# A change to a kernel

A Trainium2 kernel in raw Bass. Each change is traced through the code before it is run; then its result is given, and at the end why.

## The inputs

From the reference program:

~~~python
D_MODEL = 1024
BATCH = 1
SEQ = 256
DEPTH = 2
CHUNK = 64
WINDOW = 128
WINDOW_CHUNKS = WINDOW // CHUNK
EPS = 1e-6
NEG_INF = -1e30
N_Q_HEADS = 8
N_KV_HEADS = 2
HEAD_DIM = 64
ATTN_WIDTH = N_Q_HEADS * HEAD_DIM
KV_WIDTH = N_KV_HEADS * HEAD_DIM
GLA_HEADS = 4
GLA_WIDTH = D_MODEL - ATTN_WIDTH
GLA_HEAD_V = GLA_WIDTH // GLA_HEADS
GLA_KEY_WIDTH = GLA_WIDTH // 2
GLA_HEAD_K = GLA_KEY_WIDTH // GLA_HEADS
GATE_RANK = 16
GATE_TAU = 16.0
D_FF = 2816
IN_COLS = ATTN_WIDTH + 2 * KV_WIDTH + 2 * GLA_KEY_WIDTH + GLA_WIDTH + GATE_RANK + GLA_WIDTH
kernel_name = "hymba_swa_sink_gla_macaron"
_drawn_inputs = setup_inputs
def setup_inputs(seed: int = 0) -> dict:
    key = jax.random.key(seed)
    ks = jax.random.split(key, 24)
    nrm = lambda k, shape, scale: jax.random.normal(k, shape, jnp.float32) * scale
    gain = lambda k, shape: 1.0 + 0.02 * jax.random.normal(k, shape, jnp.float32)
    L, D, F = DEPTH, D_MODEL, D_FF
    return {
        "x": jax.random.normal(ks[0], (BATCH, SEQ, D), jnp.float32),
        "ffn1_norm": gain(ks[1], (L, D)),
        "ffn1_w_gate": nrm(ks[2], (L, D, F), D ** -0.5),
        "ffn1_w_up": nrm(ks[3], (L, D, F), D ** -0.5),
        "ffn1_w_down": nrm(ks[4], (L, F, D), F ** -0.5),
        "mix_norm": gain(ks[5], (L, D)),
        "w_in": nrm(ks[6], (L, D, IN_COLS), D ** -0.5),
        "attn_sinks": nrm(ks[7], (L, N_Q_HEADS), 0.5),
        "attn_out_norm": gain(ks[8], (L, ATTN_WIDTH)),
        "gla_gate_up": nrm(ks[9], (L, GATE_RANK, GLA_KEY_WIDTH), GATE_RANK ** -0.5),
        "gla_gate_bias": nrm(ks[10], (L, GLA_KEY_WIDTH), 0.1),
        "gla_out_norm": gain(ks[11], (L, GLA_HEAD_V)),
        "w_out": nrm(ks[12], (L, D, D), D ** -0.5),
        "ffn2_norm": gain(ks[13], (L, D)),
        "ffn2_w_gate": nrm(ks[14], (L, D, F), D ** -0.5),
        "ffn2_w_up": nrm(ks[15], (L, D, F), D ** -0.5),
        "ffn2_w_down": nrm(ks[16], (L, F, D), F ** -0.5),
        "final_norm": gain(ks[17], (D,)),
    }
def setup_inputs(seed=0):
    import zlib
    import numpy as np
    out = dict(_drawn_inputs(seed))
    spreads = {}
    factors = {'ffn1_norm': 3.634,
     'attn_out_norm': 13.384,
     'gla_gate_bias': 2.728,
     'gla_out_norm': 20.429,
     'ffn2_norm': 6.114,
     'final_norm': 8.248,
     'attn_sinks': 4.845}
    for name, (base, spread) in spreads.items():
        noise = np.random.default_rng([zlib.crc32(name.encode()), seed]).standard_normal(out[name].shape)
        drawn = base * np.exp(spread * noise) if base else spread * noise
        out[name] = __import__('jax').numpy.asarray(drawn.astype(out[name].dtype))
    for name, factor in factors.items():
        out[name] = (out[name] * factor).astype(out[name].dtype)
    return out
~~~

## The kernel

This version passes the check below. Parts that the changes do not touch are left out, as marked.

~~~python
from contextlib import ExitStack
import concourse.bass as bass
from concourse import mybir
F32 = mybir.dt.float32
F32R = mybir.dt.float32r
I32 = mybir.dt.int32
ALU = mybir.AluOpType
ACT = mybir.ActivationFunctionType
AX = mybir.AxisListType
P = 128
SEQ = 256
D = 1024
DEPTH = 2
KT = D // P
TT = SEQ // P
FF = 2816
UC = 256
GROUPS = FF // UC
FT = UC // P
# ... lines 20 to 22 left out
HD = 64
GH = 4
# ... lines 25 to 28 left out
SLOT = KT * UC
WIDE = UC + RANK
# ... lines 31 to 40 left out
K_DIST, K_MASK, K_ID = 0, SEEN, SEEN + P
NCST = K_ID + P
FU = 3 * GROUPS
MU = 15
LU = 2 * FU + MU
FFN_TURN = (0, (FU + MU) // 3)
# ... lines 47 to 52 stand in the diff
PAIRED = [M_Q0, M_Q1, M_WO, M_WO + 1, M_WO + 2]
BLOCKS = ((1, 64, 192), (0, 256, 128))
ST = 1
WARM = 14
# ... lines 57 to 61 left out
def trunk(nc, xt, par_d, gain0_d, cst_d, fg, fu, fd, w_in, w_out, out):
    ctx = ExitStack()
    with ctx:
        def sb(name, shape, dt=F32):
            return ctx.enter_context(nc.sbuf_tensor(name, shape, dt))
        def sem(name):
            return ctx.enter_context(nc.semaphore(name))
        raw = sb("raw", [P, 3, KT * WIDE])
        whi = sb("whi", [P, 3, KT * WIDE], F32R)
        wlo = sb("wlo", [P, 3, KT * WIDE], F32R)
        resid = sb("resid", [P, KT, SEQ])
        rs_v = sb("rs_v", [P, 8])
        rs_t = sb("rs_t", [P, 8], I32)
        xhi = sb("xhi", [P, KT, SEQ], F32R)
        xlo = sb("xlo", [P, KT, SEQ], F32R)
        sq = sb("sq", [P, KT, SEQ])
        sqsum = sb("sqsum", [P, SEQ])
        sqsum_a = sb("sqsum_a", [P, SEQ])
        par = sb("par", [P, NPAR])
        gain0 = sb("gain0", [P, KT])
        cst = sb("cst", [P, NCST])
# ... lines 83 to 86 left out
        rs_y = sb("rs_y", [P, 8])
# ... lines 88 to 128 left out
        mixlo = [at_parts[:, 1, k, :] for k in range(4)] + [xlo[:, k, :] for k in range(4, KT)]
        ps = [ctx.enter_context(nc.psum_tensor(f"ps{i}", [P, 512], F32)) for i in range(8)]
        acc = [ps[4 + i][:, :].rearrange("p (m t) -> p m t", m=2) for i in range(4)]
        def tiles(bank):
            return ps[bank][:, :].rearrange("p (m t) -> p m t", m=2)
        def split_views(slot, width, halves):
            r, h, lo = raw[:, slot, 0:width], whi[:, slot, 0:width], wlo[:, slot, 0:width]
# ... lines 136 to 139 left out
        ident = cst[:, K_ID:K_ID + P]
        dist = cst[:, K_DIST:K_DIST + SEEN]
        mask = cst[:, K_MASK:K_MASK + P].bitcast(I32)
        loaded = [sem(f"loaded{i}") for i in range(3)]
# ... lines 144 to 151 stand in the diff
        s_set = sem("buffers_set")
        s_keep = sem("keep_set")
        table_in = sem("table_in")
        hi_done = sem("hi_done")
        lo_done = sem("lo_done")
        unit_done = sem("unit_done")
        acc_pair = sem("acc_pair")
        resid_up = sem("resid_up")
        xhi_done = sem("xhi_done")
        xlo_done = sem("xlo_done")
        sq_done = sem("sq_done")
        sum_step = sem("sum_step")
        r_copied = sem("r_copied")
        sqsum_done = sem("sqsum_done")
# ... lines 166 to 188 left out
        osq_done, oss_done, rG_ps = (
            sem(n) for n in ("osq_done", "oss_done", "rG_ps"))
        am_done, mhi_done, mlo_done = sem("am_done"), sem("mhi_done"), sem("mlo_done")
        scaled_done = sem("scaled_done")
# ... lines 193 to 198 stand in the diff
                sp.wait_ge(lo_done, 3 * turn + slot - 2)
                sp.sem_inc(waits_met, 1)
                dst = raw[:, slot, 0:width]
                if shape:
                    dst = dst.rearrange(*shape[0], **shape[1])
                sp.dma_start(dst, src).then_inc(loaded[slot], 16)
            by_k = (("p (k c) -> p k c",), dict(k=KT))
            by_f = (("p (k c) -> p k c",), dict(k=FT))
            def up_unit(w, l, g):
                return w[bass.ds(l, 1), :, bass.ds(g * UC, UC)].rearrange("a (k p) c -> p (a k) c", p=P)
            def down_unit(w, l, g):
                return w[bass.ds(l, 1), bass.ds(g * UC, UC), :].rearrange("a (k p) c -> p (a k) c", p=P)
            def group0(f, l, turn):
                load(0, turn, up_unit(fg[f], l, 0), SLOT, by_k)
                load(1, turn, up_unit(fu[f], l, 0), SLOT, by_k)
            def group(f, l, g, turn):
# ... lines 215 to 235 stand in the diff
                sp.dma_start(par[:, :], par_d[bass.ds(l, 1), :, :].rearrange("a p n -> p (a n)")).then_inc(s_par, 16)
                with sp.Fori(2, GROUPS) as g:
                    group(0, l, g, t0)
                load(2, t0 + GROUPS - 1, down_unit(fd[0], l, GROUPS - 1), SLOT, by_f)
                tm = t0 + MIX_TURN
                wi = w_in[bass.ds(l, 1), :, :].rearrange("a (k p) c -> p (a k) c", p=P)
                cols = {M_KV: C_K, M_V1: C_VG + UC, M_QG: C_QG, M_KG: C_KG, M_V0: C_VG,
                        M_R0: C_RG, M_R1: C_RG + UC}
                for i in range(MU):
                    if i in cols:
                        n = WIDTH[i] // KT
                        src, shape = wi[:, :, cols[i]:cols[i] + n], by_k
                    elif i in PAIRED:
# ... lines 249 to 257 left out
                        sp.wait_ge(lo_done, 3 * (tm + i // 3) + i % 3 - 2)
                        sp.sem_inc(waits_met, 1)
                        sp.dma_start(*halves[0]).then_inc(half_loaded[i % 3], 16)
                        sp.dma_start(*halves[1]).then_inc(loaded[i % 3], 16)
# ... lines 262 to 276 left out
            for m in range(KT // 2):
                sp.wait_ge(s_fin[m], 1)
                sp.dma_start(out[:, 2 * m:2 * m + 2, :], sq[:, 2 * m:2 * m + 2, :]).then_inc(s_out, 16)
            sp.wait_ge(s_out, 16 * (KT // 2))
        @block.tensor
        def _(pe):
            def three(o, w_hi, w_lo, x_hi, x_lo, start, stop):
                pe.matmul(o, w_hi, x_hi, start=start, stop=False, skip_group_check=True)
                pe.matmul(o, w_hi, x_lo, start=False, stop=False, skip_group_check=True)
                return pe.matmul(o, w_lo, x_hi, start=False, stop=stop, skip_group_check=True)
            def split_ready(slot, turn):
                pe.wait_ge(lo_done, 3 * turn + slot + 1)
            def weights(slot, k, per, a, n):
                return (whi[:, slot, k * per + a:k * per + a + n], wlo[:, slot, k * per + a:k * per + a + n])
            def up_tile(o, slot, ft):
                for k in range(KT):
                    w_hi, w_lo = weights(slot, k, UC, ft * P, P)
                    last = three(o, w_hi, w_lo, xhi[:, k, :], xlo[:, k, :], k == 0, k == KT - 1)
                return last
            def up(slot, turn, bank):
                split_ready(slot, turn)
                for ft in range(FT):
                    last = up_tile(tiles(bank)[:, ft, :], slot, ft)
                last.then_inc(unit_done, 1)
            def down(slot, turn, hb, first):
                split_ready(slot, turn)
                for ft in range(FT):
                    for m in range(KT):
                        w_hi, w_lo = weights(slot, ft, D, m * P, P)
                        last = three(acc[m // 2][:, m % 2, :], w_hi, w_lo, hhi[hb][:, ft, :], hlo[hb][:, ft, :],
                                     first and ft == 0 and m % 2 == 0, False)
                last.then_inc(unit_done, 1)
            def finish(slot, turn, per_k, x_hi, x_lo, pairs):
                split_ready(slot, turn)
                for m in range(KT):
                    for n, (h, lo) in enumerate(zip(x_hi, x_lo)):
                        w_hi, w_lo = weights(slot, n, per_k, m * P, P)
                        last = three(acc[m // 2][:, m % 2, :], w_hi, w_lo, h, lo, False, n == len(x_hi) - 1)
                    if m == KT - 1:
                        last.then_inc(unit_done, 1)
                    elif m % 2:
                        last.then_inc(acc_pair, 1)
            def square_sums(v):
                pe.wait_ge(sqsum_done, v + 1)
                for t in range(TT):
                    last = pe.matmul(ps[3][:, t:t + 1], sqsum[:, t * P:(t + 1) * P], ones[:, 0:1],
                                     start=True, stop=True, skip_group_check=True)
                last.then_inc(ss_done, 1)
# ... lines 325 to 332 stand in the diff
            def up_pairs(bank, slot, v):
                for p in range(KT // 2):
                    for ft in range(FT):
                        for k in (2 * p, 2 * p + 1):
                            if ft == 0:
                                pe.wait_ge(xlo_done, KT * v + k + 1)
                            w_hi, w_lo = weights(slot, k, UC, ft * P, P)
                            last = three(tiles(bank)[:, ft, :], w_hi, w_lo, xhi[:, k, :], xlo[:, k, :],
                                         k == 0 and ft == 0, k == KT - 1)
                last.then_inc(unit_done, 1)
# ... lines 343 to 394 stand in the diff
                split_ready(1, t)
                pe.wait_ge(resid_up, 4 * (v + 1))
                up_tile(tiles(7)[:, 0, :], 1, 0)
                square_sums(v)
                up_tile(tiles(7)[:, 1, :], 1, 1).then_inc(unit_done, 1)
            def ffn(f, l):
                t = l * TURNS + FFN_TURN[f]
# ... lines 402 to 416 stand in the diff
                else:
                    pe.wait_ge(resid_up, 4 * (3 * l + 1))
                down(1, t + 1, 0, True)
                with pe.Fori(2, GROUPS) as g:
                    pe.wait_ge(a_done, grp + g)
                    up(2, t + g - 1, 0)
                    pe.wait_ge(u_done, grp + g)
                    up(0, t + g, 1)
# ... lines 425 to 427 left out
                finish(2, t + GROUPS - 1, D, [hhi[1][:, i, :] for i in range(FT)],
                       [hlo[1][:, i, :] for i in range(FT)], True)
            def project(i, t, o, between=None):
                slot, turn = i % 3, t + i // 3
# ... lines 432 to 436 left out
                last.then_inc(unit_done, 1)
            def project_tokens(i, t, outs, between=None):
                slot, turn = i % 3, t + i // 3
                split_ready(slot, turn)
                per = WIDTH[i] // KT
                for tt in range(TT):
                    for k in range(KT):
                        w_hi, w_lo = weights(slot, k, per, 0, per)
# ... lines 445 to 448 left out
                last.then_inc(unit_done, 1)
            def scores(s, l):
                j, b, bank = s // 2, HD * (s % 2), 5 + s % 3
# ... lines 452 to 459 left out
            def turn_probs(s, l):
                bank = 5 + s % 3
# ... lines 462 to 469 left out
            def mix(l):
# ... lines 471 to 530 left out
                for j in range(4):
                    bank = (7, 5)[j // 2]
# ... lines 533 to 547 left out
                pe.sem_inc(waits_met, 1)
                for c in range(3):
                    if c == 1:
                        pe.wait_ge(A_ev, 2 * ev)
                        pe.sem_inc(waits_met, 1)
# ... lines 553 to 569 left out
                for h in range(GH):
                    j = h // 2
                    for tt in range(TT):
                        pe.matmul(o_tile(h)[:, tt * P:(tt + 1) * P], vg[:, tt, h * P:(h + 1) * P],
                                  AT[:, 4 * (h % 2) + 2 * j + tt, :],
                                  start=(h < 2 and tt == 0), stop=False, skip_group_check=True)
                spread([ps[3][:, 256:512]], 5 * l + 2, rs_y, TT).then_inc(rA_ps, 1)
                pe.wait_ge(st_done, 5 * ev)
                for j in range(2):
                    for c in range(1, NCH):
                        for h in (2 * j, 2 * j + 1):
                            b = DK * (h % 2)
                            last = pe.matmul(o_tile(h)[:, c * CHUNK:(c + 1) * CHUNK], Sta[b:b + DK, c - 1, j, :],
                                             qe[b:b + DK, j, c * CHUNK:(c + 1) * CHUNK],
                                             start=False, stop=True, skip_group_check=True)
                            if j == 1 and c == NCH - 1:
# ... lines 586 to 593 stand in the diff
                                             start=True, stop=True, skip_group_check=True)
                    last.then_inc(oss_done, 1)
                pe.wait_ge(rg_ev, 2 * l + 1)
                project(M_R1, t, tiles(0), gla_sums)
                pe.wait_ge(at_ev, 2 * ev)
                for i in range(M_WO, MU - 1):
                    slot, turn = i % 3, t + i // 3
                    split_ready(slot, turn)
# ... lines 602 to 606 left out
                    for n, k in enumerate(ks):
                        for m in range(KT):
                            w_hi, w_lo = weights(slot, n, D, m * P, P)
                            last = three(acc[m // 2][:, m % 2, :], w_hi, w_lo, mixhi[k], mixlo[k],
                                         k == 0 and m % 2 == 0, False)
                    last.then_inc(unit_done, 1)
                    if i == M_WO + 1:
                        pe.wait_ge(o_ev, 2 * ev)
                        spread([ps[1], ps[2]], 5 * l + 3, rs_y, 8).then_inc(rG_ps, 1)
                pe.wait_ge(mlo_done, 4 * ev)
                i, ks = MU - 1, WO_K[-1]
                finish(i % 3, t + i // 3, D, [mixhi[k] for k in ks], [mixlo[k] for k in ks], True)
            pe.sem_inc(unit_done, ST)
            pe.wait_ge(s_set, 1)
# ... lines 621 to 628 stand in the diff
                begin_ffn(3 * l + 2, l * TURNS + FFN_TURN[1])
                ffn(1, l)
                if l < DEPTH - 1:
                    begin_ffn(3 * (l + 1), (l + 1) * TURNS)
            for p in range(1, KT // 2):
# ... lines 634 to 640 stand in the diff
                                         start=m == 2 and t == 0, stop=m == KT - 1, skip_group_check=True)
            last.then_inc(ss_done, 1)
            spread_r(5 * DEPTH, rs_y)
        @block.scalar
        def _(act):
            def split_hi(slot, turn, width=SLOT, halves=False):
                act.wait_ge(loaded[slot], 16 * turn)
                act.wait_ge(unit_done, ST + 3 * turn + slot - 2)
                r, h, _ = split_views(slot, width, halves)
# ... lines 650 to 657 stand in the diff
                    act.wait_ge(resid_up, 4 * v + p + 1)
                    for m in (2 * p, 2 * p + 1):
                        nc.scalar.activation(xhi[:, m, :], resid[:, m, :], ACT.Copy,
                                             scale=gain[:, m:m + 1]).then_inc(xhi_done, 1)
            def squares():
                for half in range(2):
                    four = slice(4 * half, 4 * half + 4)
                    nc.scalar.activation(sq[:, four, :], resid[:, four, :], ACT.Square).then_inc(sq_done, 1)
# ... lines 666 to 668 left out
            def h_hi(hb, n, turn=None):
                act.wait_ge(h_done, n + 1)
                if turn is not None:
                    act.wait_ge(unit_done, ST + 3 * turn + 2)
                nc.scalar.activation(hhi[hb][:, :, :], h32[:, :, :], ACT.Copy).then_inc(hhi_done, 1)
            def ffn(f, l, after):
                t = l * TURNS + FFN_TURN[f]
# ... lines 676 to 682 stand in the diff
                with act.Fori(1, GROUPS - 1) as g:
                    split_hi(2, t + g)
                    silu(grp + g)
                    split_hi(0, t + g + 1)
                    h_hi(0, grp + g, t + g)
                    split_hi(1, t + g + 1)
                g = GROUPS - 1
                split_hi(2, t + g)
# ... lines 691 to 693 left out
            def mix(l):
# ... lines 695 to 701 left out
                def v_out(i, outs):
                    act.wait_ge(unit_done, ST + 3 * t + i + 1)
# ... lines 704 to 711 left out
                act.wait_ge(unit_done, ST + 3 * t + M_V1 + 1)
# ... lines 713 to 759 left out
                for b in range(2):
                    act.wait_ge(pv_ps, 2 * l + b + 1)
                    nc.scalar.copy(at32[:, 2 * b:2 * b + 2, :], tiles((7, 5)[b])).then_inc(at_ev, 1)
                    act.wait_ge(at_ev, 2 * l + b + 1)
                    nc.scalar.activation(sq[:, 2 * b:2 * b + 2, :], at32[:, 2 * b:2 * b + 2, :],
                                         ACT.Square).then_inc(asq_done, 1)
                def mixed_hi(dst, src):
                    nc.scalar.activation(dst, src, ACT.Copy).then_inc(mhi_done, 1)
# ... lines 768 to 773 left out
                for b in range(2):
                    act.wait_ge(o_ps, 2 * l + b + 1)
                    nc.scalar.copy(o32[:, b:4:2, :], tiles(1 + b)).then_inc(o_ev, 1)
                    act.wait_ge(o_ev, 2 * l + b + 1)
                    nc.scalar.activation(sq[:, 4 + b:8:2, :], o32[:, b:4:2, :],
                                         ACT.Square).then_inc(osq_done, 1)
# ... lines 780 to 782 left out
                split_mix(12)
                split_mix(13)
                for b in range(2):
# ... lines 786 to 791 stand in the diff
            for p in range(PIECES):
                act.wait_ge(s_x[p], 32)
# ... lines 794 to 805 stand in the diff
                    split_hi(0, t0 + MIX_TURN, WIDTH[0])
                    split_hi(1, t0 + MIX_TURN, WIDTH[1])
                    act.wait_ge(s_par, 16 * (l + 1))
# ... lines 809 to 811 left out
                t1 = t0 + FFN_TURN[1]
                split_hi(0, t1)
                split_hi(1, t1)
                gains(3 * l + 2, par[:, G_FFN2:G_FFN2 + KT])
                split_hi(2, t1)
                squares()
                def to_next():
                    if l < DEPTH - 1:
                        split_hi(0, t0 + TURNS)
# ... lines 821 to 826 left out
            for p in range(KT // 2):
                act.wait_ge(resid_up, 4 * v + p + 1)
                nc.scalar.activation(sq[:, 2 * p:2 * p + 2, :], resid[:, 2 * p:2 * p + 2, :],
                                     ACT.Square).then_inc(sq_done, 1)
            for m in range(KT):
                nc.scalar.activation(work[:, m, :], resid[:, m, :], ACT.Copy,
                                     scale=par[:, G_NEXT + m:G_NEXT + m + 1]).then_inc(scaled_done, 1)
        @block.vector
        def _(dve):
            def split_lo(slot, turn, width=SLOT, halves=False):
                dve.wait_ge(hi_done, 3 * turn + slot + 1)
                r, h, lo = split_views(slot, width, halves)
                nc.vector.tensor_tensor(lo, r, h.bitcast(F32), ALU.subtract).then_inc(lo_done, 1)
            def gain_lo(v, m, gain):
                dve.wait_ge(xhi_done, KT * v + m + 1)
                nc.vector.scalar_tensor_tensor(out=xlo[:, m, :], in0=resid[:, m, :], scalar=gain[:, m:m + 1],
                                               in1=xhi[:, m, :].bitcast(F32), op0=ALU.mult, op1=ALU.subtract
# ... lines 844 to 854 stand in the diff
                    if p < 3:
                        dve.wait_ge(acc_pair, 3 * (v - 1) + p + 1)
                    else:
                        dve.wait_ge(unit_done, ST + last_unit + 1)
                    x = resid[:, 2 * p:2 * p + 2, :]
                    nc.vector.scalar_tensor_tensor(out=x, in0=acc[p], scalar=scale, in1=x,
                                                   op0=ALU.mult, op1=ALU.add).then_inc(resid_up, 1)
# ... lines 862 to 867 left out
            def rsqrt(call, sums, n, count, y):
# ... lines 869 to 874 left out
                then(1, nc.vector.tensor_scalar(v, sums, 1.0 / count, EPS, ALU.mult, ALU.add))
                then(2, nc.vector.tensor_scalar(t, v.bitcast(I32), 1, None, ALU.logical_shift_right))
                then(3, nc.vector.tensor_scalar(y.bitcast(I32), t, -1.0, MAGIC, ALU.mult, ALU.add))
                for k in (4, 7, 10):
# ... lines 879 to 881 left out
                    then(k + 2, nc.vector.scalar_tensor_tensor(out=y, in0=a, scalar=1.5, in1=y,
                                                               op0=ALU.add, op1=ALU.mult))
            def norm_r(v, call, y):
                dve.wait_ge(ss_done, v + 1)
                rsqrt(call, ps[3][:, 0:TT], TT, D, y[:, 0:TT])
# ... lines 887 to 893 stand in the diff
                dve.wait_ge(sum_step, steps + 2)
                nc.vector.tensor_tensor(sqsum[:, :], sq[:, 0, :], sq[:, 1, :], ALU.add).then_inc(sqsum_done, 1)
            def norm_b(v):
                dve.wait_ge(rb_ps, v + 1)
                nc.vector.tensor_copy(rB[:, :], ps[3][:, 256:512]).then_inc(rb_done, 1)
            def r_tiles(n):
                return rB[:, :].unsqueeze(1).to_broadcast([P, n, SEQ])
            def gate_out(n, unit, bank=0):
                dve.wait_ge(unit_done, ST + unit + 1)
                nc.vector.tensor_tensor(a32[:, :, :], tiles(bank), r_tiles(2), ALU.mult).then_inc(a_done, 1)
            def up_out(n, unit, bank=1):
                dve.wait_ge(unit_done, ST + unit + 1)
                nc.vector.tensor_tensor(u32[:, :, :], tiles(bank), r_tiles(2), ALU.mult).then_inc(u_done, 1)
# ... lines 907 to 909 left out
            def h_lo(hb, n):
                dve.wait_ge(hhi_done, n + 1)
                nc.vector.tensor_tensor(hlo[hb][:, :, :], h32[:, :, :], hhi[hb][:, :, :].bitcast(F32),
                                        ALU.subtract).then_inc(hlo_done, 1)
            def ffn(f, l, v, after):
# ... lines 915 to 921 stand in the diff
                up_out(grp, 3 * t + 1, 7)
                split_lo(1, t + 1)
                h_lo(0, grp)
                with dve.Fori(1, GROUPS - 1) as g:
                    split_lo(2, t + g)
                    gate_out(grp + g, 3 * (t + g) - 1)
                    split_lo(0, t + g + 1)
                    up_out(grp + g, 3 * (t + g))
                    h_lo(0, grp + g)
                    split_lo(1, t + g + 1)
                g = GROUPS - 1
                split_lo(2, t + g)
# ... lines 934 to 937 left out
            def mix(l):
                t = l * TURNS + MIX_TURN
                v = 3 * l + 1
                ev = l + 1
                def split_mix(i):
# ... lines 943 to 949 stand in the diff
                norm_b(v)
                dve.wait_ge(rb_done, v + 1)
                done(M_KV)
                nc.vector.tensor_tensor(kv[:, :, :], tiles(0), r_tiles(2), ALU.mult).then_inc(kv_ev, 1)
# ... lines 954 to 956 left out
                def q_out(half, bank):
                    nc.vector.scalar_tensor_tensor(out=qT[:, 2 * half:2 * half + 2, :], in0=tiles(bank),
# ... lines 959 to 974 left out
                nc.vector.scalar_tensor_tensor(out=la[:, :, :], in0=z[:, :, :], scalar=0.0, in1=az[:, :, :],
                                               op0=ALU.min, op1=ALU.subtract).then_inc(la_done, 1)
                dve.wait_ge(la_done, ev)
                for j in range(2):
                    nc.vector.tensor_tensor_scan(bb[:, j, :], keep[:, :], la[:, j, :], 0.0,
                                                 ALU.mult, ALU.add).then_inc(b_done, 1)
# ... lines 981 to 1001 left out
                def normalised(half):
# ... lines 1003 to 1005 left out
                    nc.vector.tensor_tensor(Lt[:, h, :], L[:, h, :], es[:, h, :], ALU.add).then_inc(inv_step, 1)
# ... lines 1007 to 1025 left out
                nc.vector.tensor_tensor(kg[:, :, :], tiles(2), r_tiles(2), ALU.mult).then_inc(kg_ev, 1)
# ... lines 1027 to 1036 left out
                for b in range(2):
                    dve.wait_ge(A_ps, 2 * l + b + 1)
                    dve.sem_inc(waits_met, 1)
                    nc.vector.copy_predicated(AT[:, 4 * b:4 * b + 4, :], mask.unsqueeze(1).to_broadcast([P, 4, P]),
# ... lines 1041 to 1046 left out
                for c in (1, 2):
                    dve.wait_ge(st_done, 5 * l + 2 * c - 1)
                    for j in range(2):
                        new = upd[c][:, j, :]
                        last_token = (c + 1) * CHUNK - 1
                        nc.vector.scalar_tensor_tensor(out=Sta[:, c, j, :], in0=Sta[:, c - 1, j, :],
                                                       scalar=eb[:, j, last_token:last_token + 1], in1=new,
# ... lines 1054 to 1060 stand in the diff
                rsqrt(5 * l + 2, ps[3][:, 0:TT], TT, 512, rs_y[:, 0:TT])
                done(M_R0)
                nc.vector.tensor_tensor(sg[:, 0:2, :], tiles(0), r_tiles(2), ALU.mult).then_inc(rg_ev, 1)
                dve.wait_ge(rA_ps, ev)
# ... lines 1065 to 1071 left out
                def mixed_lo(b, dst, src, hi):
                    dve.wait_ge(mhi_done, 4 * l + b + 1)
                    nc.vector.tensor_tensor(dst, src, hi.bitcast(F32), ALU.subtract
                                            ).then_inc(mlo_done, 1)
                for b in range(2):
                    two = slice(2 * b, 2 * b + 2)
# ... lines 1078 to 1081 left out
                nc.vector.tensor_tensor(sg[:, 2:4, :], tiles(0), r_tiles(2), ALU.mult).then_inc(rg_ev, 1)
# ... lines 1083 to 1092 left out
                for b in range(2):
                    o = o32[:, 2 * b:2 * b + 2, :]
                    nc.vector.tensor_tensor(o, o, tiles(1 + b), ALU.mult).then_inc(am_done, 1)
                for b in range(2):
                    two = slice(4 + 2 * b, 6 + 2 * b)
                    mixed_lo(2 + b, xlo[:, two, :], o32[:, 2 * b:2 * b + 2, :], xhi[:, two, :])
# ... lines 1099 to 1106 left out
            dve.wait_ge(s_set, SETS)
            dve.wait_ge(s_gain0, 16)
            for p in range(PIECES):
# ... lines 1110 to 1122 stand in the diff
                t1 = t0 + FFN_TURN[1]
                def to_mixer():
                    split_lo(0, t0 + MIX_TURN, WIDTH[0])
                    dve.wait_ge(s_par, 16 * (l + 1))
                    residual(3 * l + 1, 3 * (t0 + MIX_TURN) - 1, 0.5, par[:, G_MIX:G_MIX + KT])
                    split_lo(1, t0 + MIX_TURN, WIDTH[1])
                def to_next():
                    if l < DEPTH - 1:
# ... lines 1131 to 1144 stand in the diff
            residual(v, 3 * DEPTH * TURNS - 1, 0.5, None)
            dve.wait_ge(ss_done, v + 1)
            rsqrt(5 * DEPTH, ps[3][:, 0:TT], TT, D, rs_y[:, 0:TT])
# ... lines 1148 to 1150 left out
            for p in range(KT // 2 - 1):
                nc.vector.tensor_tensor(sq[:, 2 * p:2 * p + 2, :], work[:, 2 * p:2 * p + 2, :],
                                        ps[3][:, 256:512].unsqueeze(1).to_broadcast([P, 2, SEQ]),
                                        ALU.mult).then_inc(s_fin[p], 1)
        @block.gpsimd
        def _(pool):
            def add(o, a, b):
# ... lines 1158 to 1164 stand in the diff
            pool.wait_ge(r_copied, 1)
            nc.gpsimd.tensor_tensor(sq[:, KT - 2:KT, :], work[:, KT - 2:KT, :],
                                    rB[:, :].unsqueeze(1).to_broadcast([P, 2, SEQ]), ALU.mult
                                    ).then_inc(s_fin[KT // 2 - 1], 1)
def _layouts(a):
    import numpy as np
    def tiles(g):
        return np.ascontiguousarray(g.reshape(-1, P).T)
    x = np.ascontiguousarray(a["x"][0].T.reshape(KT, P, SEQ).transpose(1, 0, 2))
    par = np.zeros((DEPTH, P, NPAR), np.float32)
    for l in range(DEPTH):
        par[l, :, G_MIX:G_MIX + KT] = tiles(a["mix_norm"][l])
        par[l, :, G_FFN2:G_FFN2 + KT] = tiles(a["ffn2_norm"][l])
        par[l, :, G_NEXT:G_NEXT + KT] = tiles(a["ffn1_norm"][l + 1] if l + 1 < DEPTH else a["final_norm"])
# ... lines 1179 to 1198 left out
def kernel(**inputs):
# ... lines 1200 to 1203 left out
    x, par, gain0 = _layouts(a)
    arrays = {"xt": x, "par": par, "gain0": gain0, "cst": _constants()}
    weights = ["ffn1_w_gate", "ffn2_w_gate", "ffn1_w_up", "ffn2_w_up", "ffn1_w_down", "ffn2_w_down", "w_in", "w_out"]
# ... lines 1207 to 1216 left out
~~~

## The check

Each version is built for the chip and then run in the instruction-level simulator with its race detector on. The run must end, and the outputs must be finite and agree with the reference within bounds. A version can fail by a data race, a semaphore race, a deadlock, NaN or inf, wrong values, a read of memory that it has not written, or a refusal by the build. The simulator fills memory that was never written with NaN and refuses most reads of bytes that still belong to an earlier tile.

## Change 1, to the kernel above

~~~diff
--- before.py
+++ after.py
@@ -47,6 +47,7 @@
 MIX_TURN = FU // 3
 TURNS = LU // 3
 PIECES = KT // 2
+QUEUED = 2
 WO_K = [(0,), (1,), (2, 3), (4,), (5,), (6, 7)]
 WIDTH = [SLOT, KT * WIDE] + [SLOT] * 7 + [D * len(ks) for ks in WO_K]
 (M_KV, M_V1, M_Q0, M_Q1, M_QG, M_KG, M_V0, M_R0, M_R1, M_WO) = range(10)
@@ -144,8 +145,9 @@
         waits_met = sem("waits_met")
         half_loaded = [sem(f"half_loaded{i}") for i in range(3)]
         s_x = [sem(f"x_loaded{p}") for p in range(KT // 2)]
-        s_piece = [[sem(f"piece{u}_{p}") if u else s_x[p] for p in range(PIECES)] for u in range(3)]
+        s_piece = [[sem(f"piece{u}_{p}") if u else s_x[p] for p in range(PIECES)] for u in range(4)]
         hi_piece, lo_piece = sem("hi_piece"), sem("lo_piece")
+        first_sq = sem("first_sq")
         s_gain0 = sem("gain0_loaded")
         s_par = sem("par_loaded")
         s_cst = sem("cst_loaded")
@@ -193,6 +195,11 @@
         s_fin = [sem(f"fin{p}") for p in range(KT // 2)]
         s_out = sem("stored")
         block = ctx.enter_context(nc.Block())
+        def first_piece(q, u, p):
+            w, c = ((fg[0], 0), (fu[0], 0), (fg[0], UC), (fu[0], UC))[u]
+            q.dma_start(raw[:, u % 3, 2 * p * UC:(2 * p + 2) * UC].rearrange("p (k c) -> p k c", k=2),
+                        w[0, 2 * p * P:(2 * p + 2) * P, c:c + UC].rearrange("(k p) c -> p k c", p=P)
+                        ).then_inc(s_piece[u][p], 16)
         @block.sync
         def _(sp):
             def load(slot, turn, src, width, shape):
@@ -215,21 +222,27 @@
                 load(2, turn + g - 1, up_unit(fg[f], l, g), SLOT, by_k)
                 load(0, turn + g, up_unit(fu[f], l, g), SLOT, by_k)
                 load(1, turn + g, down_unit(fd[f], l, g - 1), SLOT, by_f)
-            for u, (w, c) in enumerate(((fg[0], 0), (fu[0], 0), (fg[0], UC))):
-                pieces = w[0, :, c:c + UC].rearrange("(k p) c -> p k c", p=P)
-                for p in range(PIECES):
-                    two = slice(2 * p, 2 * p + 2)
-                    if u == 0:
-                        sp.dma_start(resid[:, two, :], xt[:, two, :]).then_inc(s_x[p], 16)
-                    if u == 0 and p == 0:
-                        sp.dma_start(gain0[:, :], gain0_d).then_inc(s_gain0, 16)
-                    sp.dma_start(raw[:, u, 0:SLOT].rearrange("p (k c) -> p k c", k=KT)[:, two, :],
-                                 pieces[:, two, :]).then_inc(s_piece[u][p], 16)
-                if u == 1:
-                    sp.dma_start(cst[:, :], cst_d).then_inc(s_cst, 16)
+            sp.dma_start(gain0[:, :], gain0_d).then_inc(s_gain0, 16)
+            for p in range(PIECES):
+                two = slice(2 * p, 2 * p + 2)
+                sp.dma_start(resid[:, two, :], xt[:, two, :]).then_inc(s_x[p], 16)
+                if p >= QUEUED:
+                    first_piece(sp, 0, p)
+                first_piece(sp, 1, p)
+                if p >= QUEUED:
+                    first_piece(sp, 2, p)
+            sp.dma_start(cst[:, :], cst_d).then_inc(s_cst, 16)
+            for p in range(PIECES):
+                if p < PIECES - 1:
+                    sp.wait_ge(lo_piece, 3 * p + 1)
+                else:
+                    sp.wait_ge(lo_done, 1)
+                sp.sem_inc(waits_met, 1)
+                first_piece(sp, 3, p)
             for l in range(DEPTH):
                 t0 = l * TURNS
-                load(0, t0 + 1, up_unit(fu[0], l, 1), SLOT, by_k)
+                if l:
+                    load(0, t0 + 1, up_unit(fu[0], l, 1), SLOT, by_k)
                 load(1, t0 + 1, down_unit(fd[0], l, 0), SLOT, by_f)
                 sp.wait_ge(xlo_done, KT * (3 * l + 1))
                 sp.sem_inc(waits_met, 1)
@@ -325,8 +338,7 @@
             def spread(o, call, y, n):
                 pe.wait_ge(rs_step, RS * (call + 1))
                 for i in range(n):
-                    last = pe.matmul(o[i // 4][:, i % 4 * P:(i % 4 + 1) * P], y[:, i:i + 1].to_broadcast([P, P]), ident,
-                                     start=True, stop=True, skip_group_check=True)
+                    last = pe.transpose(o[i // 4][:, i % 4 * P:(i % 4 + 1) * P], y[:, i:i + 1].to_broadcast([P, P]), ident)
                 return last
             def spread_r(call, y):
                 spread([ps[3][:, 256:512]], call, y, TT).then_inc(rb_ps, 1)
@@ -343,52 +355,58 @@
             def keep_warm():
                 for _ in range(2):
                     pe.matmul(ps[3][:, 0:P], ones[:, :], ones[:, :], start=True, stop=True, skip_group_check=True)
-            def first_pieces(u, bank):
+            def piece_hi(u, p, bank):
+                if p < PIECES - 1:
+                    pe.wait_ge(hi_piece, 3 * p + u + 1)
+                else:
+                    pe.wait_ge(hi_done, u + 1)
+                for k in (2 * p, 2 * p + 1):
+                    for ft in range(FT):
+                        pe.matmul(tiles(bank)[:, ft, :], weights(u, k, UC, ft * P, P)[0], xhi[:, k, :],
+                                  start=k == 0 and ft == 0, stop=False, skip_group_check=True)
+            def piece_lo(u, p, bank):
+                for k in (2 * p, 2 * p + 1):
+                    pe.wait_ge(xlo_done, k + 1)
+                    for ft in range(FT):
+                        pe.matmul(tiles(bank)[:, ft, :], weights(u, k, UC, ft * P, P)[0], xlo[:, k, :],
+                                  start=False, stop=False, skip_group_check=True)
+                if p < PIECES - 1:
+                    pe.wait_ge(lo_piece, 3 * p + u + 1)
+                else:
+                    split_ready(u, 0)
+                for k in (2 * p, 2 * p + 1):
+                    for ft in range(FT):
+                        last = pe.matmul(tiles(bank)[:, ft, :], weights(u, k, UC, ft * P, P)[1], xhi[:, k, :],
+                                         start=False, stop=k == KT - 1, skip_group_check=True)
+                if p == PIECES - 1:
+                    last.then_inc(unit_done, 1)
+            def first_units():
+                for p in range(PIECES):
+                    piece_hi(0, p, 2)
+                    if p == 0:
+                        keep_warm()
+                    piece_hi(1, p, 7)
+                    if p == 0:
+                        keep_warm()
+                    if p == PIECES - 1:
+                        square_sums(0)
+                    piece_lo(0, p, 2)
+                    piece_hi(2, p, 0)
+                    piece_lo(1, p, 7)
+                    piece_lo(2, p, 0)
+                pe.wait_ge(s_cst, 16)
+                spread_r(0, rs_y)
                 for p in range(PIECES):
                     if p < PIECES - 1:
-                        pe.wait_ge(lo_piece, (PIECES - 1) * u + p + 1)
+                        pe.wait_ge(lo_piece, 3 * (PIECES - 1) + p + 1)
                     else:
-                        split_ready(u, 0)
+                        split_ready(0, 1)
                     for ft in range(FT):
                         for k in (2 * p, 2 * p + 1):
-                            w_hi, w_lo = weights(u, k, UC, ft * P, P)
-                            last = three(tiles(bank)[:, ft, :], w_hi, w_lo, xhi[:, k, :], xlo[:, k, :],
+                            w_hi, w_lo = weights(0, k, UC, ft * P, P)
+                            last = three(tiles(1)[:, ft, :], w_hi, w_lo, xhi[:, k, :], xlo[:, k, :],
                                          k == 0 and ft == 0, k == KT - 1)
                 last.then_inc(unit_done, 1)
-            def first_group():
-                def gate_hi(p):
-                    if p < PIECES - 1:
-                        pe.wait_ge(hi_piece, p + 1)
-                    else:
-                        pe.wait_ge(hi_done, 1)
-                    for k in (2 * p, 2 * p + 1):
-                        pe.wait_ge(xhi_done, k + 1)
-                        for ft in range(FT):
-                            pe.matmul(tiles(2)[:, ft, :], weights(0, k, UC, ft * P, P)[0], xhi[:, k, :],
-                                      start=k == 0 and ft == 0, stop=False, skip_group_check=True)
-                def gate_lo(p):
-                    for k in (2 * p, 2 * p + 1):
-                        pe.wait_ge(xlo_done, k + 1)
-                        for ft in range(FT):
-                            pe.matmul(tiles(2)[:, ft, :], weights(0, k, UC, ft * P, P)[0], xlo[:, k, :],
-                                      start=False, stop=False, skip_group_check=True)
-                    if p < PIECES - 1:
-                        pe.wait_ge(lo_piece, p + 1)
-                    else:
-                        split_ready(0, 0)
-                    for k in (2 * p, 2 * p + 1):
-                        for ft in range(FT):
-                            last = pe.matmul(tiles(2)[:, ft, :], weights(0, k, UC, ft * P, P)[1], xhi[:, k, :],
-                                             start=False, stop=k == KT - 1, skip_group_check=True)
-                    return last
-                for p in range(PIECES):
-                    gate_hi(p)
-                    keep_warm()
-                    if p:
-                        gate_lo(p - 1)
-                        keep_warm()
-                gate_lo(PIECES - 1).then_inc(unit_done, 1)
-                first_pieces(1, 7)
             def begin_ffn(v, t):
                 split_ready(0, t)
                 up_pairs(2, 0, v)
@@ -402,15 +420,13 @@
                 v = 3 * l + 2 * f
                 grp = (2 * l + f) * GROUPS
                 if l == 0 and f == 0:
-                    square_sums(0)
-                    first_pieces(2, 0)
-                    spread_r(0, rs_y)
+                    first_units()
                 else:
                     split_ready(2, t)
                     up_tile(tiles(0)[:, 0, :], 2, 0)
                     spread_r(5 * l + 4 * f, rs_y)
                     up_tile(tiles(0)[:, 1, :], 2, 1).then_inc(unit_done, 1)
-                up(0, t + 1, 1)
+                    up(0, t + 1, 1)
                 pe.wait_ge(hlo_done, grp + 1)
                 if f:
                     pe.wait_ge(resid_up, 4 * (3 * l + 3))
@@ -586,8 +602,9 @@
                                 last.then_inc(o_ps, 1)
                 def gla_sums():
                     pe.wait_ge(am_done, 4 * l + 2)
-                    pe.wait_ge(osq_done, 2 * ev)
-                    for h in range(GH):
+                    for h in (0, 2, 1, 3):
+                        if h < 2:
+                            pe.wait_ge(osq_done, 2 * l + h + 1)
                         for tt in range(TT):
                             last = pe.matmul(ps[3][:, 2 * h + tt:2 * h + tt + 1],
                                              sq[:, 4 + h, tt * P:(tt + 1) * P], ones[:, 0:1],
@@ -621,8 +638,6 @@
             for _ in range(WARM):
                 pe.matmul(ps[3][:, 0:P], ones[:, :], ones[:, :], start=True, stop=True, skip_group_check=True)
             pe.wait_ge(s_set, SETS)
-            first_group()
-            pe.wait_ge(s_cst, 16)
             for l in range(DEPTH):
                 ffn(0, l)
                 mix(l)
@@ -634,7 +649,7 @@
                 if p == 1:
                     pe.wait_ge(sqsum_done, 3 * DEPTH + 1)
                 else:
-                    pe.wait_ge(sq_done, 6 * DEPTH + p + 1)
+                    pe.wait_ge(sq_done, 2 * (3 * DEPTH - 1) + p + 1)
                 for t in range(TT):
                     for m in (2 * p, 2 * p + 1):
                         last = pe.matmul(ps[3][:, t:t + 1], sq[:, m, t * P:(t + 1) * P], ones[:, 0:1],
@@ -650,8 +665,10 @@
                 nc.scalar.activation(h, r, ACT.Copy).then_inc(hi_done, 1)
             def first_hi(u, p):
                 act.wait_ge(s_piece[u][p], 16 if u else 32)
+                if u == 3:
+                    act.wait_ge(unit_done, ST + 1)
                 c = slice(2 * p * UC, (2 * p + 2) * UC)
-                nc.scalar.activation(whi[:, u, c], raw[:, u, c], ACT.Copy
+                nc.scalar.activation(whi[:, u % 3, c], raw[:, u % 3, c], ACT.Copy
                                      ).then_inc(hi_piece if p < PIECES - 1 else hi_done, 1)
             def gains(v, gain):
                 for p in range(KT // 2):
@@ -676,7 +693,8 @@
                 grp = (2 * l + f) * GROUPS
                 act.wait_ge(table_in, 2 * l + f + 1)
                 nc.scalar.activation(unread[:, :], ones[:, 0:2], ACT.Silu).then_inc(table_in, 1)
-                split_hi(0, t + 1)
+                if l or f:
+                    split_hi(0, t + 1)
                 split_hi(1, t + 1)
                 silu(grp)
                 h_hi(0, grp)
@@ -786,6 +804,9 @@
                     act.wait_ge(am_done, 4 * l + b + 3)
                     mixed_hi(xhi[:, 4 + 2 * b:6 + 2 * b, :], o32[:, 2 * b:2 * b + 2, :])
                 split_mix(14)
+            for p in range(QUEUED):
+                first_piece(act, 0, p)
+                first_piece(act, 2, p)
             act.wait_ge(s_set, SETS)
             nc.scalar.activation(unread[:, :], ones[:, 0:2], ACT.Copy).then_inc(table_in, 1)
             act.wait_ge(s_gain0, 16)
@@ -794,12 +815,12 @@
                 for m in (2 * p, 2 * p + 1):
                     nc.scalar.activation(xhi[:, m, :], resid[:, m, :], ACT.Copy,
                                          scale=gain0[:, m:m + 1]).then_inc(xhi_done, 1)
-                first_hi(0, p)
-            for u in (1, 2):
-                for p in range(PIECES):
+                for u in range(3):
                     first_hi(u, p)
-                if u == 1:
-                    squares()
+                two = slice(2 * p, 2 * p + 2)
+                nc.scalar.activation(sq[:, two, :], resid[:, two, :], ACT.Square).then_inc(first_sq, 1)
+            for p in range(PIECES):
+                first_hi(3, p)
             for l in range(DEPTH):
                 t0 = l * TURNS
                 def to_mixer():
@@ -844,11 +865,11 @@
                                                ).then_inc(xlo_done, 1)
             def first_lo(u, p):
                 if p < PIECES - 1:
-                    dve.wait_ge(hi_piece, (PIECES - 1) * u + p + 1)
+                    dve.wait_ge(hi_piece, 3 * p + u + 1 if u < 3 else 3 * (PIECES - 1) + p + 1)
                 else:
                     dve.wait_ge(hi_done, u + 1)
-                c = slice(2 * p * UC, (2 * p + 2) * UC)
-                nc.vector.tensor_tensor(wlo[:, u, c], raw[:, u, c], whi[:, u, c].bitcast(F32), ALU.subtract
+                c, slot = slice(2 * p * UC, (2 * p + 2) * UC), u % 3
+                nc.vector.tensor_tensor(wlo[:, slot, c], raw[:, slot, c], whi[:, slot, c].bitcast(F32), ALU.subtract
                                         ).then_inc(lo_piece if p < PIECES - 1 else lo_done, 1)
             def residual(v, last_unit, scale, gain):
                 for p in range(KT // 2):
@@ -887,7 +908,7 @@
             def flat(a, b):
                 return sq[:, a:b, :].rearrange("p m t -> p (m t)")
             def sum_squares(v, steps):
-                dve.wait_ge(sq_done, 2 * (v + 1))
+                dve.wait_ge(sq_done, 2 * v)
                 nc.vector.tensor_tensor(flat(0, 4), flat(0, 4), flat(4, 8), ALU.add).then_inc(sum_step, 1)
                 dve.wait_ge(sum_step, steps + 1)
                 nc.vector.tensor_tensor(flat(0, 2), flat(0, 2), flat(2, 4), ALU.add).then_inc(sum_step, 1)
@@ -915,7 +936,11 @@
                 t = l * TURNS + FFN_TURN[f]
                 grp = (2 * l + f) * GROUPS
                 norm_r(v, 5 * l + 4 * f, rs_y)
-                split_lo(0, t + 1)
+                if l or f:
+                    split_lo(0, t + 1)
+                else:
+                    for p in range(PIECES):
+                        first_lo(3, p)
                 norm_b(v)
                 dve.wait_ge(rb_done, v + 1)
                 gate_out(grp, 3 * t, 2)
@@ -943,7 +968,7 @@
                     split_lo(i % 3, t + i // 3, WIDTH[i], halves=i in (M_Q0, M_Q1))
                 def done(i):
                     dve.wait_ge(unit_done, ST + 3 * t + i + 1)
-                sum_squares(v, 7 * l + 2)
+                sum_squares(v, 7 * l + 3)
                 split_mix(2)
                 norm_r(v, 5 * l + 1, rcol)
                 split_mix(3)
@@ -1054,7 +1079,7 @@
                                                        op0=ALU.mult, op1=ALU.add).then_inc(st_done, 1)
                 dve.wait_ge(asq_done, 2 * ev)
                 nc.vector.tensor_tensor(flat(0, 2), flat(0, 2), flat(2, 4), ALU.add).then_inc(sum_step, 1)
-                dve.wait_ge(sum_step, 7 * l + 5)
+                dve.wait_ge(sum_step, 7 * l + 6)
                 nc.vector.tensor_tensor(sqsum_a[:, :], sq[:, 0, :], sq[:, 1, :], ALU.add).then_inc(asum_done, 1)
                 split_mix(9)
                 dve.wait_ge(ass_done, ev)
@@ -1110,13 +1135,17 @@
                 dve.wait_ge(s_x[p], 32)
                 for m in (2 * p, 2 * p + 1):
                     gain_lo(0, m, gain0)
-                first_lo(0, p)
+                for u in range(3):
+                    first_lo(u, p)
+                if p:
+                    dve.wait_ge(first_sq, p + 1)
+                    if p > 1:
+                        dve.wait_ge(sum_step, p - 1)
+                    nc.vector.tensor_tensor(flat(0, 2), flat(0, 2), flat(2 * p, 2 * p + 2), ALU.add
+                                            ).then_inc(sum_step, 1)
+            dve.wait_ge(sum_step, 3)
+            nc.vector.tensor_tensor(sqsum[:, :], sq[:, 0, :], sq[:, 1, :], ALU.add).then_inc(sqsum_done, 1)
             dve.sem_inc(resid_up, KT // 2)
-            for u in (1, 2):
-                for p in range(PIECES):
-                    first_lo(u, p)
-                if u == 1:
-                    sum_squares(0, 0)
             dve.wait_ge(s_cst, 16)
             for l in range(DEPTH):
                 t0 = l * TURNS
@@ -1131,14 +1160,14 @@
                         split_lo(0, t0 + TURNS)
                         residual(3 * l + 3, 3 * (t0 + TURNS) - 1, 0.5, par[:, G_NEXT:G_NEXT + KT])
                         split_lo(1, t0 + TURNS)
-                        sum_squares(3 * l + 3, 7 * l + 7)
+                        sum_squares(3 * l + 3, 7 * l + 8)
                         split_lo(2, t0 + TURNS)
                 ffn(0, l, 3 * l, to_mixer)
                 mix(l)
                 split_lo(0, t1)
                 residual(3 * l + 2, 3 * t1 - 1, 1.0, par[:, G_FFN2:G_FFN2 + KT])
                 split_lo(1, t1)
-                sum_squares(3 * l + 2, 7 * l + 5)
+                sum_squares(3 * l + 2, 7 * l + 6)
                 split_lo(2, t1)
                 ffn(1, l, 3 * l + 2, to_next)
             v = 3 * DEPTH
@@ -1158,7 +1187,7 @@
                 return nc.gpsimd.tensor_tensor(o, a, b, ALU.add)
             def flat(a, b):
                 return sq[:, a:b, :].rearrange("p m t -> p (m t)")
-            pool.wait_ge(sq_done, 6 * DEPTH + 2)
+            pool.wait_ge(sq_done, 2 * (3 * DEPTH - 1) + 2)
             add(flat(2, 4), flat(0, 2), flat(2, 4)).then_inc(sqsum_done, 1)
             pool.wait_ge(scaled_done, KT)
             pool.wait_ge(ss_done, 3 * DEPTH + 1)
~~~

### Trace

1. Hunks in order.
- Constant `QUEUED = 2`.
- `s_piece` grows to four rows (pieces of unit 3); new `first_sq`.
- `first_piece(q, u, p)`: a DMA into `raw[:, u % 3, ...]`, raising `s_piece[u][p]`.
- SP start: pieces reordered, unit 3 (`fu[0]`, column UC) sent to slot 0; `load(0, t0 + 1, ...)` is now under `if l:`.
- `spread`: matmul becomes `pe.transpose`.
- PE first group: `piece_hi`, `piece_lo`, `first_units` on banks 2, 7, 0, then bank 1; `up(0, t + 1, 1)` moves into the else branch.
- `gla_sums`: head order 0, 2, 1, 3 with split `osq_done` waits.
- Final PE and pool waits on `sq_done` lowered by 2.
- ACT: `first_hi` for u=3, `split_hi(0, t + 1)` under `if l or f`, two pieces each of units 0 and 2 queued on ACT, squares per piece.
- DVE: `first_lo` renumbered, `sum_squares` counts shifted, the first sum built per piece.

2. `s_x[p]` for u=0: is 32 met by the right DMAs? The SP `resid` DMA adds 16, and `first_piece` with u=0 adds 16 (ACT queue for p=0,1; SP for p=2,3). The total is exactly 32, so `act.wait_ge(s_piece[u][p], 16 if u else 32)` passes only when both have landed. Rows 1, 2 and 3 have one DMA per semaphore. The Trainium skill's DMA engines page says that only the full 16 per DMA means that all of its data has landed, and each wait asks for the full count.

3. `hi_piece` numbering. ACT issues, for p=0..2, u=0,1,2, giving counts 1..9; at p=3 the three go to `hi_done` 1, 2, 3. Unit 3 gives `hi_piece` 10, 11, 12 and `hi_done` 4. PE's `3 * p + u + 1` and DVE's `3 * (PIECES - 1) + p + 1` agree: p=0,u=0 is 1; p=2,u=2 is 9; u=3,p=0 is 10. `lo_piece` follows the same order. The numbers match.

4. Does `piece_hi` lose the `xhi_done` wait? The two `xhi` activations of piece p precede `first_hi(0, p)` on ACT, whose queue is strict FIFO, and the increment of `hi_piece` is on that later activation. `xlo` is still waited for by `pe.wait_ge(xlo_done, k + 1)`. No read of unwritten bytes arises here.

5. Reuse of slot 0 by unit 3. SP waits `lo_piece >= 3 * p + 1`, i.e. `first_lo(0, p)`, which itself waited for the hi copy; for p=3 it waits `lo_done >= 1`. So `raw` piece p is free. ACT overwrites `whi[0]` after `unit_done >= ST + 1` = 2; PE raised 1 by `ST`, and the next increment is on the last matmul of `piece_lo(0, 3, 2)`. That matmul followed all lo waits for unit 0, so DVE's reads of `whi[0]` are over as well. DVE rewrites `wlo[0]` only after the new hi copy. The overwrites are ordered.

6. Can the new PE order block itself? At p=3: `piece_hi` 0 and 1, `square_sums(0)` waiting `sqsum_done >= 1`. DVE reaches that sum after `first_sq` 4, produced by ACT after the p=3 hi copies; ACT blocks only later, in `first_hi(3, 0)`, on unit 0. Then `spread_r(0)` waits for DVE's `norm_r`, which needs only `ss_done`. DVE's `first_lo(3, p)` comes before `norm_b`, and PE issues the spread before unit 3's matmuls. No cycle here.

7. Sum counts. DVE adds at p=1,2,3 raise `sum_step` to 1, 2, 3, and p=2 waits 1, p=3 waits 2, the last waits 3. The old first sum made 2 steps, so later bases move from 7l+2 to 7l+3, 5 to 6 and 7 to 8, as written. `squares()` is no longer called for v=0, so `sq_done` for v is 2v: v=1 waits 2. The end waits become 10+p+1 for DEPTH 2. These agree.

8. Bookkeeping of `loaded[0]`. `load` ends with `sp.dma_start(dst, src).then_inc(loaded[slot], 16)`. ACT's ordinary split is unchanged: `act.wait_ge(loaded[slot], 16 * turn)`. Before the change, turn 0 came through pieces and turn 1 of slot 0 raised `loaded[0]` to 16, turn 2 to 32. Now turn 1 of slot 0 is unit 3, whose DMAs raise `s_piece[3][p]`, and `if l:` skips the load at l=0. Does any line make up the missing 16?
   `first_piece` raises only `s_piece`. The SP start, the ACT start and, from `dve.wait_ge(s_set, SETS)` on, the DVE start are printed, and none raises `loaded[0]`. No hunk compensates elsewhere.

9. Run it. l=0, f=0, t=0. ACT's `ffn` skips `split_hi(0, 1)`, does `split_hi(1, 1)` needing `loaded[1] >= 16`: SP's `load(1, 1)` supplies it after `lo_done >= 2`. SP then enters `Fori(2, GROUPS)` with g=2: `load(2, 1)` gives `loaded[2]` = 16; `load(0, turn + g)` is turn 2 and waits `lo_done >= 4`, met by unit 3, and gives `loaded[0]` = 16; `load(1, 2)` gives `loaded[1]` = 32 after `lo_done >= 5`.
   ACT's loop, first trip g=1: `split_hi(2, 1)` waits `loaded[2] >= 16`, passes. Then `split_hi(0, t + g + 1)` is turn 2 and waits `loaded[0] >= 32`. The value is 16.

10. Can SP bring the next 16? g=3: `load(2, 2)` waits `lo_done >= 3 * 2 + 2 - 2` = 6, met by slot 2 of turn 1. `load(0, 3)` waits `lo_done >= 3 * 3 + 0 - 2` = 7. The seventh `lo_done` is `split_lo(0, 2)`, which waits `hi_done >= 3 * 2 + 0 + 1` = 7, and that is the very activation ACT is holding. SP waits for DVE, DVE for ACT, ACT for SP. This closes a cycle on every schedule; PE then stops at `up(0, 2, 1)`.

11. Remaining places. `gla_sums`: h=0 waits 2l+1, covering `sq[:, 4:8:2]` (heads 0 and 2); h=1 waits 2l+2 for heads 1 and 3. That order suits. `spread`: operands stay fp32 in SBUF and PSUM out is fp32; the PSUM page says a transpose writes its input dtype, and the TensorE page gives `in.T @ identity`, the same product as before. Whether the group check takes issue with the dropped `skip_group_check` cannot be seen; no printed line shows an open conflict.

12. Weighing. The early pipeline orders its buffers well; the missing 16 on `loaded[0]` is certain and stalls in the first feed-forward block, before any output. No race or unwritten read was found ahead of it. The forecast is a hang, with ACT stuck at `loaded[0] >= 32`; a build refusal over the transpose is a small alternative.

Verdict before the run: it deadlocks (chance of passing: 4 in 100).

### Result

The version deadlocked.

~~~text
DeadlockException: Deadlock detected!
simulate(): machine quiescent with 7 timeline(s) still parked — deadlock:
  Core 0: ACT waits for SP, SP waits for DVE, DVE waits for ACT.
  The program has branches, so an instruction said to be still to come may never run.
  Core 0: ACT is stuck at I-5978 (FusedRegOps, just before kernel.py:665): loaded0 (Sem100) is 16 and must be >= 32. SP I-106 (DMACopy, kernel.py:211) adds 16 on each pass of its loop, and SP is stuck in that loop at I-105; 17 more instructions would add to it.
  Core 0: SP is stuck at I-105 (EventSemaphore, just before kernel.py:211): lo_done (Sem133) is 6 and must be >= 7. DVE I-4935 (TensorTensor, kernel.py:860) adds 1 on each pass of its loop, and DVE is stuck in that loop at I-4947; 60 more instructions would add to it.
  Core 0: DVE is stuck at I-4947 (TensorTensor, kernel.py:860): hi_done (Sem132) is 6 and must be >= 7. ACT I-4199 (Activation, kernel.py:665) adds 1 on each pass of its loop, and ACT is stuck in that loop at I-5978; 60 more instructions would add to it.
  Core 0: PL is stuck at I-5928 (TensorTensor, kernel.py:1187): sq_done (Sem139) is 0 and must be >= 12. ACT I-4253 (Activation, kernel.py:682) would add 1, but comes 27 instructions after I-5978, where ACT is stuck; 13 more instructions would add to it.
  Core 0: PE is stuck at I-5966 (FusedRegOps, just before kernel.py:297): u_done (Sem149) is 1 and must be >= 2. DVE I-4951 (TensorTensor, kernel.py:927) would add 1, but comes 2 instructions after I-4947, where DVE is stuck; 10 more instructions would add to it.
~~~

## Trying a fix

Steps 8 to 10 found it: `loaded0` is 16 where ACT needs 32, since unit 3 replaced slot 0's turn 1 load without raising it. SP's `lo_done` 7 and DVE's `hi_done` 7 close the ring. The repair can supply one landed-DMA 16, from unit 3's last piece.

~~~diff
--- before.py
+++ after.py
@@ -146,5 +146,6 @@
         half_loaded = [sem(f"half_loaded{i}") for i in range(3)]
         s_x = [sem(f"x_loaded{p}") for p in range(KT // 2)]
-        s_piece = [[sem(f"piece{u}_{p}") if u else s_x[p] for p in range(PIECES)] for u in range(4)]
+        s_piece = [[sem(f"piece{u}_{p}") if u else s_x[p] for p in range(PIECES)] for u in range(3)]
+        s_piece.append([sem(f"piece3_{p}") for p in range(PIECES - 1)] + [loaded[0]])
         hi_piece, lo_piece = sem("hi_piece"), sem("lo_piece")
         first_sq = sem("first_sq")
~~~

Unit 3's last DMA brings `loaded[0]` to 16, the count `first_hi(3, 3)` waits for, and turn 2's load brings it to 32. That load follows `lo_done >= 4`, hence ACT's wait at 16, so no semaphore race is added. Later turns regain `16 * turn`. The deadlock came early, so the transposes outside the first block, the `gla_sums` order and the shifted counts have not run yet; recounted, they agree, and the remaining risk is modest. Chance of passing: 85 in 100.

The patched version passed the check.

The run confirms that the missing 16 on `loaded[0]` was the fault and that no second one stopped the check; the patched version was not run on a chip. The patch cures it: the increment again comes from a DMA that brings turn 1's data, and ACT's wait for that piece still asks for 16. It adds no order and gives up no part of the change. The transposes and the `gla_sums` order passed only together with the rest.

## Why change 1 failed

The rule that decides the case comes from the code: `split_hi` asks for `act.wait_ge(loaded[slot], 16 * turn)`, so each turn from 1 on must add 16 to its slot's semaphore, whichever DMAs bring the data. In the kernel before the change, the unconditional `load(0, t0 + 1, ...)` supplied that 16 for turn 1 of slot 0.

A chip would hang too. The waits cannot be met, which the Trainium skill's page on debugging hangs lists as a cause.

The trace in hindsight. The forecast was right, and steps 8 to 10 decided it.

Step 10 is false in one place: "PE then stops at `up(0, 2, 1)`". PE stops one line earlier, at `pe.wait_ge(u_done, grp + g)` with g=2: `u_done` is 1 and must be 2, because `up_out(grp + g, ...)` for g=1 comes after DVE's blocked `split_lo(0, 2)`.

The first result rules out step 12's alternative, a build refusal over the transpose, since the program was built and simulated. It also bears out step 6 as far as that run went: the first units completed. The patched version ran to the end and passed, which agrees with steps 7 and 11 on the shifted counts and the head order.

To carry over. When a first load is moved from a shared counting semaphore to semaphores of its own, recount every later wait on the shared one, since a threshold computed from the turn number still expects the removed increment.
